# A change to a kernel

A Trainium2 kernel in Tile. Each change is traced through the code before it is run; then its result is given, and at the end why.

## The inputs

From the reference program:

~~~python
D_MODEL = 1024
BATCH = 1
SEQ = 256
DEPTH = 1
MEM_LEN = 256
EPS = 1e-6
CHUNK = 64
SSD_D_INNER = D_MODEL
SSD_HEAD_DIM = 64
SSD_HEADS = SSD_D_INNER // SSD_HEAD_DIM
SSD_GROUPS = 2
SSD_STATE = 128
SSD_CONV = 4
SSD_CONV_CH = SSD_D_INNER + 2 * SSD_GROUPS * SSD_STATE
DT_MIN = 1e-3
DT_MAX = 1e-1
GLA_HEADS = 4
GLA_DK = D_MODEL // 2
GLA_DV = D_MODEL
GLA_HEAD_K = GLA_DK // GLA_HEADS
GLA_HEAD_V = GLA_DV // GLA_HEADS
GLA_GATE_RANK = 16
GLA_TAU = 16.0
XATTN_HEADS = 4
XATTN_HEAD_DIM = D_MODEL // XATTN_HEADS
D_FF = -((-8 * D_MODEL) // (3 * 256)) * 256
IN_SIZES = (SSD_D_INNER, SSD_CONV_CH, SSD_HEADS,
            GLA_DK, GLA_DK, GLA_DV, GLA_DV, GLA_GATE_RANK,
            D_MODEL, D_MODEL)
IN_WIDTH = sum(IN_SIZES)
DEPTH_2 = 2
N_META = 16
N_MIXERS = 2
SB_HEADS = 16
SB_HEAD_DIM = D_MODEL // SB_HEADS
Q_BLOCK = 128
LRU_WIDTH = D_MODEL
LRU_BLOCKS = 8
LRU_BLOCK_DIM = LRU_WIDTH // LRU_BLOCKS
CONV_WIDTH = 4
LRU_C = 8.0
D_FF_2 = 4 * D_MODEL
def setup_inputs(seed=0):
    out = dict(first_inputs(seed))
    for name, value in second_inputs(seed + 1).items():
        if name != "x":
            out[name + "_2"] = value
    return out
def setup_inputs(seed=0):
    import zlib
    import numpy as np
    out = dict(_drawn_inputs(seed))
    spreads = {}
    factors = {'ssd_conv_b': 3.063,
     'ssd_norm': 4.524,
     'gla_b_a': 8.0,
     'gla_norm': 7.939,
     'norm_xattn': 8.0,
     'norm_mem': 8.0,
     'norm_ffn': 3.404,
     'norm_mix_2': 3.08,
     'lru_conv_b_2': 23.107,
     'lru_b_rg_2': 114.941,
     'lru_b_ig_2': 29.187,
     'norm_final_2': 23.511,
     'norm_mlp_2': 4.298}
    for name, (base, spread) in spreads.items():
        noise = np.random.default_rng([zlib.crc32(name.encode()), seed]).standard_normal(out[name].shape)
        drawn = base * np.exp(spread * noise) if base else spread * noise
        out[name] = __import__('jax').numpy.asarray(drawn.astype(out[name].dtype))
    for name, factor in factors.items():
        out[name] = (out[name] * factor).astype(out[name].dtype)
    return out
~~~

## The kernel

This version passes the check below. Parts that the changes do not touch are left out, as marked.

~~~python
from contextlib import ExitStack
import numpy as np
import concourse.bass as bass
from concourse import mybir
F32 = mybir.dt.float32
F32R = mybir.dt.float32r
AF = mybir.ActivationFunctionType
ALU = mybir.AluOpType
AX = mybir.AxisListType
PSUM = bass.MemoryType.PSUM
P = 128
D = 1024
KD = D // P
S = 256
META = 16
T = S + META
# ... lines 17 to 30 left out
VEC = {}
# ... lines 32 to 39 left out
    VEC[_n] = _c
    _c += _w
N_VEC = _c
# ... lines 43 to 48 left out
def constants():
    c = np.zeros((P, N_CON), np.float32)
    i = np.arange(P)
    def put(name, a):
        c[: a.shape[0], CON[name] : CON[name] + a.shape[1]] = a
# ... lines 54 to 58 left out
def selectors():
    i = np.arange(P)
    i2 = np.zeros((P, 16), np.float32)
    i2[:16] = np.eye(16)
    i2[32:48] = np.eye(16)
    def neg(n):
        return np.where(i[:, None] >= np.arange(n)[None, :], NEG, 0.0).astype(np.float32)
    return np.concatenate([i2, neg(144), neg(128), neg(16)], 1)
class Weights:
    def __init__(self, nc, ctx, tc, w, raw=3, parts=5):
        self.nc = nc
        self.w = w
        self.raw_p = ctx.enter_context(tc.tile_pool(name="wraw", bufs=raw))
        self.hi_p = ctx.enter_context(tc.tile_pool(name="whi", bufs=parts))
        self.lo_p = ctx.enter_context(tc.tile_pool(name="wlo", bufs=parts))
        self.ahead_split = parts - 1
        self.ahead_load = parts - 1 + raw
        self.raw = {}
        self.split = {}
        self.loaded = 0
        self.done = 0
        self.order = []
    def load_to(self, n):
        while self.loaded < min(n, N_CHUNKS):
            t = self.raw_p.tile([P, 1024], F32, name="wraw")
# ... lines 84 to 86 left out
    def split_to(self, n):
        while self.done < min(n, N_CHUNKS):
            self.load_to(self.done + 1)
            raw = self.raw.pop(self.done)
            hi = self.hi_p.tile([P, 1024], F32R, name="whi")
            lo = self.lo_p.tile([P, 1024], F32R, name="wlo")
            self.nc.scalar.copy(hi, raw)
            self.nc.vector.tensor_tensor(lo, raw, hi.bitcast(F32), ALU.subtract)
            self.split[self.done] = (hi, lo)
            self.done += 1
    def get(self, *blocks):
        n, c = divmod(len(self.order), 8)
# ... lines 99 to 105 stand in the diff
        s = slice(c * P, (c + len(blocks)) * P)
# ... lines 107 to 132 stand in the diff
    copy = nc.scalar.copy
    tt = nc.vector.tensor_tensor
    ts = nc.vector.tensor_scalar
    stt = nc.vector.scalar_tensor_tensor
    mm = nc.tensor.matmul
    side = Side()
    cp = ctx.enter_context(tc.tile_pool(name="const", bufs=1))
    xs_p = ctx.enter_context(tc.tile_pool(name="xs", bufs=3))
    sm = ctx.enter_context(tc.tile_pool(name="small", bufs=2))
    ps_m = ctx.enter_context(tc.tile_pool(name="ps_m", bufs=4, space=PSUM))
    ps_a = ctx.enter_context(tc.tile_pool(name="ps_a", bufs=4, space=PSUM))
    h = cp.tile([P, KD, T], F32, name="h")
    hR = h[:, :, META:]
    con = cp.tile([P, N_CON], F32, name="con")
    vec = cp.tile([P, N_VEC], F32, name="vec")
    W = Weights(nc, ctx, tc, w)
    nc.sync.dma_start(vec, vecs)
    for k in range(0, KD, 2):
        nc.sync.dma_start(h[:, k : k + 2, META:], xT[:, k : k + 2, :])
        W.load_to(k // 2 + 1)
# ... lines 153 to 156 left out
    def V(name, i=0, rows=slice(0, P)):
        return vec[rows, VEC[name] + i : VEC[name] + i + 1]
    ident = C("ident")
    eps = cp.tile([P, 1], F32, name="eps")
    nc.vector.memset(eps, EPS)
# ... lines 162 to 165 left out
    identR = cp.tile([P, P], F32R, name="identR")
    neg = cp.tile([P, 288], F32R, name="neg")
    def tables(name):
        nc.scalar.preload_act_table_set(name)
    def psum_m():
        return ps_m.tile([P, 512], F32, name="psm")
    def psum_a():
        return ps_a.tile([P, 512], F32, name="psa")
    def show(name, ap):
        if dbg is not None and name in dbg:
            nc.sync.dma_start(dbg[name], ap)
    def flat(ap):
        return ap.rearrange("p a b -> p (a b)")
    class Split:
        def __init__(self, n=T, tiles=KD, pool=None, tag="xs"):
            pool = pool or xs_p
# ... lines 182 to 217 stand in the diff
        mm(ps, lhsT=wl, rhs=xh, start=False, stop=stop)
    def beat():
        if len(W.order) % 4 == 0:
            side.tick()
    def linear(x, cols, evac, n, c0=0, outer=0, mid=None):
        kk = x.hi.shape[1]
        sl = slice(c0, c0 + n)
        groups = [cols[:outer]] if outer else []
        groups += [[c] for c in cols[outer:]]
        i = 0
        for g in groups:
            pss = [psum_m()[:, :n] for _ in g]
# ... lines 230 to 247 stand in the diff
                mm(ps, lhsT=x.hi[:, k, s], rhs=wh, start=k == 0, stop=False)
                mm(ps, lhsT=x.hi[:, k, s], rhs=wl, start=False, stop=False)
                mm(ps, lhsT=x.lo[:, k, s], rhs=wh, start=False, stop=k == KD - 1)
            if k < KD - 1:
                beat()
        for i, ps in enumerate(pss):
            copy(dst[:, i, half * 512 : (half + 1) * 512], ps)
        beat()
    def transpose(ps, src):
        nc.tensor.transpose(ps, src, ident[: src.shape[0], : src.shape[0]])
    def softplus_small(dst, src, temps):
        na, e, u, l, d, q = temps
        stt(na, src, -1.0, src, ALU.mult, ALU.min)
        act(e, na, AF.Exp)
        yield
        ts(u, e, 1.0, None, ALU.add)
        act(l, u, AF.Ln)
        ts(d, u, -1.0, 1e-30, ALU.add, ALU.max)
        nc.vector.reciprocal(d, d)
        yield
        tt(q, l, e, ALU.mult)
        tt(q, q, d, ALU.mult)
        stt(e, u, 1.0, e, ALU.is_equal, ALU.mult)
        tt(q, q, e, ALU.add)
# ... lines 272 to 291 stand in the diff
        def tmp(name, tag="t", bufs=3):
            return wp.tile([P, 260], F32, name=name, tag=tag, bufs=bufs)
        ones512 = p.tile([P, P], F32, name="ones512")
        nc.gpsimd.memset(ones512, 1.0 / 512)
        ones256 = p.tile([P, P], F32, name="ones256")
        nc.gpsimd.memset(ones256, 1.0 / 256)
        hgn = p.tile([P, 2], F32, name="hgn")
# ... lines 299 to 304 left out
        sr = p.tile([P, KD, S], F32, name="sr")
        da = sr[:80, 2, :]
        wa = flat(sr)[:80, :512]
        nc.sync.dma_start(wa[64:80, :], wa2)
# ... lines 309 to 314 stand in the diff
            act(e, b16[:, i, :], AF.Exp, scale=-1.0 / 16)
# ... lines 316 to 327 stand in the diff
        xbc = sp.tile([P, 12, S], F32, name="xbc")
        xt = sp.tile([P, 2, 16, 64], F32, name="xt")
        cb = sp.tile([P, 2, 384], F32, name="cb")
        sz = sp.tile([P, KD, S], F32, name="sz")
        st = sp.tile([48, 384], F32R, name="cst")
        i2 = sp.tile([48, 16], F32R, name="i2")
# ... lines 334 to 347 stand in the diff
            else:
                copy(pad[:, 3 : S + 3], ps)
            convs.append(side.add(conv_rest(i, pad)))
        def conv_rest(i, pad):
            y = tmp("cv", "cv", 2)[:, :S]
            ts(y, pad[:, :S], V("conv_w", i), V("conv_b", i), ALU.mult, ALU.add)
            stt(y, pad[:, 1 : 1 + S], V("conv_w", 12 + i), y, ALU.mult, ALU.add)
            yield
            for j in range(2, 4):
                stt(y, pad[:, j : j + S], V("conv_w", 12 * j + i), y, ALU.mult, ALU.add)
            act(xbc[:, i, :], y, AF.Silu)
        def gates_gen():
            free = [xt.rearrange("p a b c -> p (a b c)")[:48, i * S : (i + 1) * S] for i in range(8)]
            R = cb.rearrange("p a b -> p (a b)")[:16]
            r48 = slice(0, 48)
            v, dt = free[6], free[7]
            ts(v, da[:48], V("dt_bias", 0, r48), None, ALU.add)
            eA = sm.tile([48, 1], F32, name="eA")
            act(eA, V("A_log", 0, r48), AF.Exp)
            yield from softplus_small(dt, v, free[:6])
            yield
            a, msk, cs = free[0], free[1], free[2]
            ts(a, dt, eA, -1.0, ALU.mult, ALU.mult)
# ... lines 371 to 386 left out
        def decay_gen():
            es = []
            for hh in range(4):
                ps = psum_a()[:, :S]
                mm(ps, lhsT=wa[64:80, hh * P : (hh + 1) * P], rhs=da[64:80, :], start=True, stop=True)
                va, e = sz[:, hh, :], sz[:, 4 + hh, :]
                ts(va, ps, V("gla_b_a", hh), None, ALU.add)
                stt(e, va, -1.0, va, ALU.mult, ALU.min)
            yield
            act(flat(sz[:, 4:, :]), flat(sz[:, 4:, :]), AF.Exp)
            yield
            act(flat(sz[:, 4:, :]), flat(sz[:, 4:, :]), AF.Ln, bias=one)
            yield
            msk = tmp("gm")[:, :S]
            nc.gpsimd.memset(msk, 1.0)
            nc.gpsimd.memset(msk.rearrange("p (c l) -> p c l", l=64)[:, :, 0:1], 0.0)
            for hh in range(4):
                va, e = sz[:, hh, :], sz[:, 4 + hh, :]
                stt(va, va, 0.0, e, ALU.min, ALU.subtract)
                nc.vector.tensor_tensor_scan(b16[:, hh, :], msk, va, 0.0, ALU.mult, ALU.add)
                if hh == 1:
                    yield
            bl = b16.rearrange("p a (c l) -> p (a c) l", l=64)[:, :, 63]
            act(dec, bl, AF.Exp, scale=1.0 / 16)
# ... lines 411 to 436 stand in the diff
        def ssd_head():
            for j in range(0, 8, 2):
                for t in range(2):
                    ps = psum_a()
# ... lines 441 to 449 left out
            for g in range(2):
# ... lines 451 to 454 left out
                copy(cb[:, g, P : 2 * P], ps[:, 2 * P : 384])
                copy(cb[:, g, 2 * P :], ps[:, P : 2 * P])
                copy(cb[:, g, :P], ps[:, :P])
                yield
        macc = p.tile([P, 2, S], F32, name="macc")
        ys = Split(S)
        def ssd_pair(j):
# ... lines 462 to 494 left out
            yj = sz[:, j, :]
            t_ = tmp("yy")[:, :S]
            stt(t_, xbc[:, j, :], V("ssd_D", j), yp, ALU.mult, ALU.add)
            tt(yj, t_, yj, ALU.mult)
            yield
            if j % 4 == 0:
                act(macc[:, g, :], yj, AF.Square)
            else:
                t_ = tmp("y2")[:, :S]
                act(t_, yj, AF.Square)
                tt(macc[:, g, :], macc[:, g, :], t_, ALU.add)
        def ssd_norm():
            rs = b16[:, :2, :]
            tables("natural_log_exp_and_others")
            rms(flat(rs), flat(macc), ones512)
            tables("exp_and_others")
            yield
# ... lines 512 to 518 stand in the diff
        for j in range(8):
            side.add(ssd_pair(j))
        rc = [("w_in", OFF["r"] + i * P) for i in range(8)]
        linear(xn, rc, ev_r, S)
        linear(xn, [("w_in", OFF["q"] + i * P) for i in range(4)], ev_q, S)
        linear(xn, [("w_in", OFF["k"] + i * P) for i in range(4)], ev_k, S)
        for half in range(2):
            tok_half(xn, "w_in", OFF["v"] + half * 512, vG, half)
        side.finish()
        side.add(ssd_norm())
        side.finish()
        show("sz", flat(sz))
        ssd.close()
        yg = Split(S)
        def gla_head(hh):
            qd = wp.tile([P, P], F32, name="qd")
            kd = wp.tile([P, P], F32, name="kd")
            nc.vector.tensor_copy(qd[:, :64], qt[:, hh, 128:192])
            ts(qd[:, 64:], qt[:, hh, 192:], dec[:, 4 * hh + 2 : 4 * hh + 3], None, ALU.mult)
            ts(kd[:, :64], kh[:, hh, :64], dec[:, 4 * hh + 1 : 4 * hh + 2], None, ALU.mult)
            nc.vector.tensor_copy(kd[:, 64:], kh[:, hh, 64:128])
            yield
            ps = psum_a()
            mm(ps[:, :P], lhsT=kt[:, hh, :P], rhs=qt[:, hh, :P], start=True, stop=True)
# ... lines 543 to 558 left out
            for c in range(2):
                o = op[:, c * S : (c + 1) * S]
                vc = slice(hh * 256 + c * P, hh * 256 + (c + 1) * P)
# ... lines 562 to 564 left out
            act(b16[:, hh, :], op[:, :S], AF.Square)
            t_ = tmp("o2")[:, :S]
            act(t_, op[:, S:], AF.Square)
            for c in range(2):
                j = 2 * hh + c
                stt(sr[:, j, :], op[:, c * S : (c + 1) * S], hgn[:, c : c + 1], sr[:, j, :], ALU.mult, ALU.mult)
            yield
            tt(b16[:, hh, :], b16[:, hh, :], t_, ALU.add)
        def gla_norm(hp, before=None):
            while before in side.q:
                yield
            rs = macc
            tables("natural_log_exp_and_others")
            rms(flat(rs), flat(b16[:, 2 * hp : 2 * hp + 2, :]), ones256)
            tables("exp_and_others")
            yield
# ... lines 581 to 587 stand in the diff
        kT = mem_p.tile([P, KD, S], F32, name="kTm")
        vM = mem_p.tile([P, 2, D], F32, name="vM")
        nc.sync.dma_start(kT, memT)
        gates_x = ExitStack()
        gp = gates_x.enter_context(tc.tile_pool(name="gates", bufs=1, side="right"))
        gates = gp.tile([P, 16, S], F32, name="gates")
        def ev_gate(i, ps):
            act(gates[:, i, :], ps, AF.Tanh, scale=0.5)
        def mem_norm():
            sq = vM.rearrange("p a b -> p (a b)")
            act(sq, flat(kT), AF.Square)
            yield
            for n in (1024, 512, 256):
                tt(sq[:, :n], sq[:, :n], sq[:, n : 2 * n], ALU.add)
            yield
            rm = sm.tile([P, T], F32, name="rstd", bufs=2)[:, :S]
            tables("natural_log_exp_and_others")
            rms(rm, sq[:, :S], onesD)
            tables("exp_and_others")
            yield
            for k in range(KD):
                stt(kT[:, k, :], kT[:, k, :], V("norm_mem", k), rm, ALU.mult, ALU.mult)
                if k % 2:
                    yield
        for hh in range(4):
            side.add(gla_head(hh))
        side.add(gla_norm(1, side.add(gla_norm(0))))
        side.add(mem_norm())
        gc = [("w_in", OFF["gs"] + i * P) for i in range(16)]
        linear(xn, gc[:13], ev_gate, S)
        side.finish()
        show("sr", flat(sr))
        left.close()
        left = ExitStack()
        p = left.enter_context(tc.tile_pool(name="memx", bufs=1))
        wp = left.enter_context(tc.tile_pool(name="memw", bufs=2))
# ... lines 624 to 630 stand in the diff
        side.finish()
        linear(m, [("w_xkv", i * P) for i in range(8)], lambda i, ps: copy(kT[:, i, :], ps), S)
        tok_half(m, "w_xkv", D, vM, 0)
        mg = Split(S)
        half = {}
        def ev_up(j):
            def ev(i, ps):
                if i == 0:
                    half[0] = wp.tile([P, S], F32, name="m0")
                    stt(half[0], gates[:, j, :], 1.0, ps, ALU.add, ALU.mult)
                else:
# ... lines 642 to 648 stand in the diff
            linear(ys, [("w_up_ssd", j * P)], ev, S)
            linear(yg, [("w_up_gla", j * P)], lambda i, ps: ev(1, ps), S)
        tables("natural_log_exp_and_others")
        n = Split(S)
# ... lines 653 to 660 stand in the diff
        xa = ExitStack()
        p = xa.enter_context(tc.tile_pool(name="xa", bufs=1))
        wp = xa.enter_context(tc.tile_pool(name="xaw", bufs=2))
        qx = p.tile([P, KD, S], F32, name="qx")
        o = Split(S)
        def ev_qx(i, ps):
            tt(qx[:, i, :], ps, rst[1], ALU.mult)
            if i % 2:
                heads.append(side.add(attend(i // 2)))
        def attend(hh):
            pr = wp.tile([P, 2, S], F32, name="pr")
            smx = wp.tile([P, 8], F32, name="smx")
            yield
            ps = psum_a()
            for t in range(2):
                for c in range(2):
                    j = 2 * hh + c
                    mm(
                        ps[:, t * S : (t + 1) * S], lhsT=qx[:, j, t * P : (t + 1) * P], rhs=kT[:, j, :],
# ... lines 680 to 682 left out
            ts(smx[:, 2:4], smx[:, :2], -1.0 / 16, None, ALU.mult)
            yield
            for t in range(2):
                act(
                    pr[:, t, :], ps[:, t * S : (t + 1) * S], AF.Exp, bias=smx[:, 2 + t : 3 + t],
                    scale=1.0 / 16, accum_out=smx[:, 4 + t : 5 + t],
                )
            nc.vector.reciprocal(smx[:, 6:8], smx[:, 4:6])
            for t in range(2):
                ts(pr[:, t, :], pr[:, t, :], smx[:, 6 + t : 7 + t], None, ALU.mult)
# ... lines 693 to 698 left out
            pT = wp.tile([P, 2, S], F32, name="pT")
            copy(flat(pT), ps)
            yield
            while hh >= 2 and not vdone:
                yield
            op = psum_a()
            for c in range(2):
# ... lines 706 to 712 stand in the diff
            rst[1] = mom2.rstd()
        linear(n, [("w_xq", i * P) for i in range(8)], ev_qx, S, outer=3, mid=rstd_x)
        tok_half(m, "w_xkv", D + 512, vM, 1)
        vdone.append(1)
        side.finish(*heads[:3])
        n = Split(S)
# ... lines 719 to 732 stand in the diff
                rst[2] = mom3.rstd()
                tables("silu_and_others")
            def ev_ff(i, ps):
# ... lines 736 to 767 stand in the diff
        with tc.tile_pool(name="sb", bufs=1) as p, tc.tile_pool(name="sbw", bufs=2) as wp:
            vT = p.tile([P, 3, D], F32, name="vT")
            tri = p.tile([P, P], F32R, name="tri")
            nc.vector.tensor_copy(tri, C("trige"))
            ones = p.tile([P, P], F32R, name="ones")
            nc.vector.tensor_copy(ones, one.to_broadcast([P, P]))
            kpad = [p.tile([P, 384], F32, name=f"kpad{i}") for i in range(3)]
            for t_ in kpad:
# ... lines 776 to 781 stand in the diff
                mm(ps, lhsT=onesD, rhs=acc2.acc, start=True, stop=True)
# ... lines 783 to 790 stand in the diff
            def residual():
                for k in range(KD):
                    tt(hR[:, k, :], hR[:, k, :], rf, ALU.mult)
                    yield
            o = Split(T)
            def v_task(i, t_):
                yield
                pt = psum_m()
                for c in range(2):
                    transpose(pt[:, c * P : (c + 1) * P], t_[:, c * P : (c + 1) * P])
                transpose(pt[:16, 256:384], t_[:, 256:])
                f = slice(i * P, (i + 1) * P)
                copy(vT[:, :2, f], pt[:, :256].rearrange("p (a b) -> p a b", b=P))
                copy(vT[:16, 2, f], pt[:16, 256:384])
                vdone.append(i)
            PARTS = ((0, 144, 0, 128, 272), (144, 288, 128, 128, 272), (288, 416, 0, 0, 128), (416, 432, 256, 256, 272))
            def pair(j, q, k):
                z = [psum_a()[:, :432] for _ in range(2)]
                for lo_, hi_, ks, q0, q1 in PARTS:
                    for i in range(2):
                        hp = slice(64 * i, 64 * i + 64)
# ... lines 812 to 826 left out
                hi = wp.tile([P, 2, 432], F32R, name="sphi")
# ... lines 828 to 832 left out
                for i in range(2):
                    last = S_[i][:, :288].rearrange("p (a b) -> p a b", b=144)[:, :, 128:]
                    for s in (hi, lo):
                        mm(S_[i], lhsT=tri, rhs=s[:, i, :], start=s is hi, stop=False)
                        mm(S_[i][:, :144], lhsT=ones, rhs=s[:, i, 144:288], start=False, stop=False)
                        mm(
                            last, lhsT=ones, rhs=s[:, i, 416:].unsqueeze(1).to_broadcast([P, 2, 16]),
                            start=False, stop=s is lo,
# ... lines 841 to 844 left out
                act(flat(e), flat(e), AF.Exp)
                yield
                while j not in vdone:
                    yield
                op = psum_m()[:, :T]
                f = [slice((2 * j + i) * 64, (2 * j + i) * 64 + 64) for i in range(2)]
# ... lines 851 to 853 left out
                for i in range(2):
                    mm(d[i][:, 128:], lhsT=vT[:, 1, f[i]], rhs=e[:, i, 144:288], start=False, stop=False)
                for i in range(2):
# ... lines 857 to 863 stand in the diff
                if c == 0:
                    qk[0] = wp.tile([P, T], F32, name="sq_")
                    stt(qk[0], ps, 0.125, rst[0], ALU.mult, ALU.mult)
                elif c == 1:
# ... lines 868 to 874 stand in the diff
            side.width = 3
            linear(n, cols, ev, T, outer=3, mid=factors)
# ... lines 877 to 883 stand in the diff
        mlp(0, n2, mom2, 0, T, put3)
        show("h5", flat(h))
        with tc.tile_pool(name="lru", bufs=1) as p, tc.tile_pool(name="lruw", bufs=2) as wp:
# ... lines 887 to 891 left out
            def lam_task():
                ts(lam[:, 6, :], vec[:, VEC["lam"] : VEC["lam"] + 8], -1.0, None, ALU.mult)
                yield from softplus_small(c8, lam[:, 6, :], [lam[:, i, :] for i in range(6)])
                ts(nc8, c8, 8.0, None, ALU.mult)
                ts(c8, c8, -8.0, None, ALU.mult)
            rg = p.tile([P, KD, T], F32, name="rg")
            iu = p.tile([P, KD, T], F32, name="iu")
            th = p.tile([P, KD, T], F32, name="th")
            gr = p.tile([P, KD, S], F32, name="gr")
            def rstd():
# ... lines 902 to 913 stand in the diff
                yield
                pr, pi = psum_a()[:, :T], psum_a()[:, :T]
                mm(pr, lhsT=gw[:, i, :], rhs=u, start=True, stop=True)
                mm(pi, lhsT=gw[:, 8 + i, :], rhs=u, start=True, stop=True)
                yield
                act(rg[:, i, :], pr, AF.Sigmoid, bias=V("b_rg", i))
                act(iu[:, i, :], pi, AF.Sigmoid, bias=V("b_ig", i))
                act(th[:, i, :], rg[:, i, :], AF.Tanh, scale=nc8[:, i : i + 1])
                tt(iu[:, i, :], iu[:, i, :], u, ALU.mult)
            def ev_gate(i, ps):
                tt(gr[:, i, :], ps, rst[3][:, META:], ALU.mult)
            y = Split(S)
            def recur():
                tables("exp_and_others")
                for i in range(8):
                    t_ = wp.tile([P, T], F32, name="lt")
                    act(rg[:, i, :], rg[:, i, :], AF.Exp, scale=c8[:, i : i + 1])
                    act(t_, rg[:, i, :], AF.Square)
                    stt(th[:, i, :], t_, 1.0, th[:, i, :], ALU.add, ALU.mult)
                    if i % 2:
                        yield
                tables("sqrt_and_others")
# ... lines 936 to 943 left out
            tables("natural_log_exp_and_others")
            side.add(lam_task())
            side.width = 2
            linear(n3, [("w_lin", D + i * P) for i in range(8)], ev_rec, T, outer=3, mid=rstd)
            side.finish()
            side.add(recur())
            linear(n3, [("w_lin", i * P) for i in range(8)], ev_gate, S, META)
            side.finish()
            tables("gelu_apprx_tanh_and_others")
# ... lines 953 to 980 stand in the diff
                rst[0] = mom.rstd()
# ... lines 982 to 993 stand in the diff
    assert len(W.order) == N_BLOCKS
    return W.order
def layout(i):
    f = np.float32
    def feat(a):
        a = np.asarray(a, f).reshape(-1, a.shape[-1])
        return np.concatenate([r.reshape(-1, P).T for r in a], axis=1)
# ... lines 1001 to 1005 left out
    def tokens(a):
        return np.ascontiguousarray(np.asarray(a, f).T.reshape(KD, P, -1).transpose(1, 0, 2))
    cols = {
        "norm_mix": feat(i["norm_mix"]), "conv_w": feat(i["ssd_conv_w"][0, :, 0, :]),
        "conv_b": feat(i["ssd_conv_b"]), "ssd_D": feat(np.repeat(i["ssd_D"], 64, axis=1)),
        "ssd_norm": feat(i["ssd_norm"]), "gla_b_a": feat(i["gla_b_a"]), "gla_norm": feat(i["gla_norm"]),
        "norm_xattn": feat(i["norm_xattn"]), "norm_mem": feat(i["norm_mem"]), "norm_ffn": feat(i["norm_ffn"]),
        "norm_final": feat(i["norm_final"][None]), "norm_mix_2": feat(i["norm_mix_2"]),
        "norm_mlp_2": feat(i["norm_mlp_2"]), "lconv_w": feat(i["lru_conv_w_2"][0]),
# ... lines 1015 to 1024 left out
def matrices(i):
    w_in = i["w_in"][0]
    dta1 = np.zeros((D, P), np.float32)
# ... lines 1028 to 1053 left out
    for at, (name, r, c) in enumerate(order):
# ... lines 1055 to 1059 left out
~~~

## The check

Each version is built for the chip and then run in the instruction-level simulator with its race detector on. The run must end, and the outputs must be finite and agree with the reference within bounds. A version can fail by a data race, a semaphore race, a deadlock, NaN or inf, wrong values, a read of memory that it has not written, or a refusal by the build. The simulator fills memory that was never written with NaN and refuses most reads of bytes that still belong to an earlier tile. Tile gives a tile its slot at its first write; tiles of one tag take their slots in the order in which the code first writes them, while other ready work may be reordered; a deadlock over slots is found when the kernel is built.

## Change 1, to the kernel above

~~~diff
--- before.py
+++ after.py
@@ -99,7 +99,7 @@
         assert c + len(blocks) <= 8
         if c == 0:
             self.split.pop(n - 1, None)
-            self.split_to(n + 1 + self.ahead_split)
+            self.split_to(min(n + 1 + self.ahead_split, self.done + 2))
             self.load_to(n + 1 + self.ahead_load)
         self.order.extend(blocks)
         hi, lo = self.split[n]
@@ -107,26 +107,39 @@
         return hi[:, s], lo[:, s]
 class Side:
     def __init__(self):
+        self.quick = []
         self.q = []
         self.width = 1
     def add(self, gen):
         self.q.append(gen)
         return gen
-    def step(self, gen):
+    def start(self, gen):
+        if hasattr(gen, "send"):
+            self.quick.append(gen)
+            self.step(self.quick, gen)
+    @staticmethod
+    def step(queue, gen):
         try:
             next(gen)
         except StopIteration:
-            self.q.remove(gen)
+            queue.remove(gen)
     def tick(self):
+        for gen in list(self.quick):
+            self.step(self.quick, gen)
         for gen in self.q[: self.width]:
-            self.step(gen)
+            self.step(self.q, gen)
+    def settle(self):
+        while self.quick:
+            for gen in list(self.quick):
+                self.step(self.quick, gen)
     def finish(self, *gens):
         gens = gens or tuple(self.q)
         while any(g in self.q for g in gens):
             for g in list(self.q):
-                self.step(g)
+                self.step(self.q, g)
                 if g is gens[-1]:
                     break
+        self.settle()
 def body(ctx, tc, w, lruw, vecs, cons, sels, xT, metaT, memT, wa2, out, dbg=None):
     nc = tc.nc
     act = nc.scalar.activation
@@ -182,36 +195,63 @@
             shape = [P, tiles, T if tag == "xs" else n]
             self.hi = pool.tile(shape, F32R, name="sp_hi", tag=tag + "hi")[:, :, :n]
             self.lo = pool.tile(shape, F32R, name="sp_lo", tag=tag + "lo")[:, :, :n]
+            self.late = set(range(tiles))
         def put(self, k, src, scale=None):
             hi, lo = self.hi[:, k, :], self.lo[:, k, :]
             if scale is None:
                 copy(hi, src)
+            else:
+                act(hi, src, AF.Copy, scale=scale)
+            yield
+            if scale is None:
                 tt(lo, src, hi.bitcast(F32), ALU.subtract)
             else:
-                act(hi, src, AF.Copy, scale=scale)
                 stt(lo, src, scale, hi.bitcast(F32), ALU.mult, ALU.subtract)
+            self.late -= set(range(KD * 4)[k]) if isinstance(k, slice) else {k}
+        def need(self, k):
+            if k in self.late:
+                side.settle()
+            assert k not in self.late
     class Moments:
-        def __init__(self, n, tag="acc"):
+        def __init__(self, n):
             self.n = n
-            self.acc = sm.tile([P, T], F32, name="acc", tag=tag, bufs=2 if tag == "acc" else 1)[:, :n]
+            self.acc = sm.tile([P, T], F32, name="acc")[:, :n]
             self.first = True
         def add(self, src):
             if self.first:
                 act(self.acc, src, AF.Square)
                 self.first = False
-            else:
-                sq = sm.tile([P, T], F32, name="sq")[:, : self.n]
-                act(sq, src, AF.Square)
-                tt(self.acc, self.acc, sq, ALU.add)
+                return
+            sq = sm.tile([P, T], F32, name="sq", bufs=3)[:, : self.n]
+            act(sq, src, AF.Square)
+            yield
+            tt(self.acc, self.acc, sq, ALU.add)
         def rstd(self):
+            side.settle()
             out = sm.tile([P, T], F32, name="rstd", bufs=2)[:, : self.n]
             rms(out, self.acc, onesD)
             return out
     def rms(out, acc, ones):
         ps = psum_a()[:, : acc.shape[1]]
         mm(ps, lhsT=ones, rhs=acc, start=True, stop=True)
-        act(out, ps, AF.Ln, bias=eps)
+        root(out, ps, acc)
+    def root(out, ms, t_):
+        act(out, ms, AF.Ln, bias=eps)
         act(out, out, AF.Exp, scale=-0.5)
+        stt(t_, ms, eps, out, ALU.add, ALU.mult)
+        tt(t_, t_, out, ALU.mult)
+        ts(t_, t_, -0.5, 1.5, ALU.mult, ALU.add)
+        tt(out, out, t_, ALU.mult)
+    def both(*gens):
+        gens = list(gens)
+        while gens:
+            for g in list(gens):
+                try:
+                    next(g)
+                except StopIteration:
+                    gens.remove(g)
+            if gens:
+                yield
     def mm3(ps, wh, wl, xh, xl, start, stop):
         mm(ps, lhsT=wh, rhs=xh, start=start, stop=False)
         mm(ps, lhsT=wh, rhs=xl, start=False, stop=False)
@@ -230,18 +270,20 @@
             for k in range(kk):
                 if mid and k == kk - 1 and g is groups[0]:
                     mid()
+                x.need(k)
                 for at, (ps, (name, col)) in enumerate(zip(pss, g)):
                     wh, wl = W.get((name, k * P, col))
                     mm3(ps, wh, wl, x.hi[:, k, sl], x.lo[:, k, sl], k == 0, k == kk - 1)
                     if not (k == kk - 1 and at == len(g) - 1):
                         beat()
             for ps in pss:
-                evac(i, ps)
+                side.start(evac(i, ps))
                 i += 1
             beat()
     def tok_half(x, name, col, dst, half):
         pss = [psum_m() for _ in range(2)]
         for k in range(KD):
+            x.need(k)
             wh, wl = W.get(*[(name, k * P, col + c * P) for c in range(4)])
             for i, ps in enumerate(pss):
                 s = slice(i * P, (i + 1) * P)
@@ -272,20 +314,29 @@
         stt(dst, src, 0.0, q, ALU.max, ALU.add)
     def block1():
         tables("natural_log_exp_and_others")
-        copy(identR, ident)
         x = Split(S)
         mom = Moments(S)
         for k in range(KD):
-            x.put(k, hR[:, k, :], V("norm_mix", k))
-            mom.add(hR[:, k, :])
+            for _ in x.put(k, hR[:, k, :], V("norm_mix", k)):
+                pass
+            if k == 3:
+                W.split_to(1)
         rst = {}
         xn = Split(S)
+        def moments():
+            for k in range(0, KD, 2):
+                yield from both(mom.add(hR[:, k, :]), mom.add(hR[:, k + 1, :]))
+                yield
+        def rstd_0():
+            side.finish()
+            rst[0] = mom.rstd()
+            side.add(normed_x())
         def normed_x():
-            rst[0] = mom.rstd()
             for k in range(KD):
-                t_ = sm.tile([P, T], F32, name="sq")[:, :S]
+                t_ = sm.tile([P, T], F32, name="sq", bufs=3)[:, :S]
                 stt(t_, hR[:, k, :], V("norm_mix", k), rst[0], ALU.mult, ALU.mult)
-                xn.put(k, t_)
+                side.start(xn.put(k, t_))
+                yield
         left = ExitStack()
         p = left.enter_context(tc.tile_pool(name="gla", bufs=1))
         wp = left.enter_context(tc.tile_pool(name="mixw", bufs=2))
@@ -309,6 +360,7 @@
         def ev_q(i, ps):
             e = tmp("eq")[:, :S]
             act(e, b16[:, i, :], AF.Exp, scale=1.0 / 16)
+            yield
             stt(qt[:, i, :], ps, 128.0 ** -0.5, e, ALU.mult, ALU.mult)
         def ev_k(i, ps):
             e = tmp("ek")[:, :S]
@@ -316,12 +368,15 @@
             eh = tmp("eh")[:, :S]
             bc = b16[:, i, :].rearrange("p (c l) -> p c l", l=64)
             tt(eh.rearrange("p (c l) -> p c l", l=64), bc[:, :, 63:64].to_broadcast([P, 4, 64]), bc, ALU.subtract)
+            yield
             act(eh, eh, AF.Exp, scale=1.0 / 16)
             tt(kt[:, i, :], ps, e, ALU.mult)
+            yield
             tt(kh[:, i, :], ps, eh, ALU.mult)
         def ev_r(i, ps):
             t_ = tmp("rt")[:, :S]
             act(t_, ps, AF.Tanh, scale=0.5)
+            yield
             stt(sr[:, i, :], t_, 1.0, ps, ALU.add, ALU.mult)
         ssd = ExitStack()
         sp = ssd.enter_context(tc.tile_pool(name="ssd", bufs=1))
@@ -334,14 +389,17 @@
         colT = sp.tile([P, 80], F32, name="colT")
         sel = xt.rearrange("p a b c -> p (a b c)")[:, :304]
         nc.sync.dma_start(sel, sels)
-        nc.vector.tensor_copy(i2, sel[:48, :16])
-        nc.vector.tensor_copy(neg, sel[:, 16:])
-        nc.vector.tensor_scalar(hgn, vec[:, VEC["gla_norm"] : VEC["gla_norm"] + 2], 0.5, None, ALU.mult)
-        convs = []
+        def prepare():
+            copy(i2, sel[:48, :16])
+            copy(neg, sel[:, 16:])
+            copy(identR, ident)
+            ts(hgn, vec[:, VEC["gla_norm"] : VEC["gla_norm"] + 2], 0.5, None, ALU.mult)
+            yield
+        convs, CONVS = [], 3
         def conv(i, ps, deferred=False):
-            while sum(g in side.q for g in convs) > 0:
+            while sum(g in side.q for g in convs) > CONVS - 1:
                 side.tick()
-            pad = tmp("pad", "pad", 2)
+            pad = tmp("pad", "pad", CONVS)
             nc.gpsimd.memset(pad[:, :3], 0.0)
             if deferred:
                 tt(pad[:, 3 : S + 3], ps, rst[0], ALU.mult)
@@ -411,26 +469,25 @@
         def head(i, ps):
             if i == 0:
                 tt(da, ps[:80], rst[0][:80], ALU.mult)
+                side.add(prepare())
+                side.add(decay_gen())
                 side.add(gates_gen())
-                side.add(decay_gen())
-                side.width = 2
-                side.tick()
             else:
-                conv(7 + i, ps, True)
+                conv(xo[i - 1], ps, True)
         def ev_z(i, ps):
             act(sz[:, i, :], ps, AF.Silu)
+        xo = [8, 9, 10, 11, 0, 1]
         xc = [("w_in", OFF["xbc"] + i * P) for i in range(12)]
         zc = [("w_in", OFF["z"] + i * P) for i in range(8)]
-        linear(x, [("dta1", 0)] + xc[8:10], head, S, outer=3, mid=normed_x)
-        linear(xn, xc[10:], lambda i, ps: conv(10 + i, ps), S)
+        side.add(moments())
+        side.width = 2
+        linear(x, [("dta1", 0)] + [xc[i] for i in xo], head, S, outer=3, mid=rstd_0)
+        side.finish()
+        tables("silu_and_others")
         for i in range(8):
-            linear(xn, [xc[i]], lambda _, ps: conv(i, ps), S)
-            if i == 1:
-                side.finish()
-                tables("silu_and_others")
-            if i >= 2:
-                linear(xn, [zc[i - 2]], lambda _, ps: ev_z(i - 2, ps), S)
-        linear(xn, zc[6:], lambda i, ps: ev_z(6 + i, ps), S)
+            if i < 6:
+                linear(xn, [xc[2 + i]], lambda _, ps: conv(2 + i, ps), S)
+            linear(xn, [zc[i]], lambda _, ps: ev_z(i, ps), S)
         side.finish()
         show("xbc", flat(xbc))
         tables("exp_and_others")
@@ -512,7 +569,7 @@
             for j in range(0, 8, 2):
                 for i in range(j, j + 2):
                     stt(sz[:, i, :], sz[:, i, :], V("ssd_norm", i), rs[:, i // 4, :], ALU.mult, ALU.mult)
-                ys.put(slice(j, j + 2), sz[:, j : j + 2, :])
+                side.start(ys.put(slice(j, j + 2), sz[:, j : j + 2, :]))
                 yield
         side.width = 2
         first = side.add(ssd_head())
@@ -581,7 +638,7 @@
             for hh in range(2 * hp, 2 * hp + 2):
                 s2 = sr[:, 2 * hh : 2 * hh + 2, :]
                 tt(s2, s2, rs[:, hh % 2, :].unsqueeze(1).to_broadcast([P, 2, S]), ALU.mult)
-                yg.put(slice(2 * hh, 2 * hh + 2), s2)
+                side.start(yg.put(slice(2 * hh, 2 * hh + 2), s2))
                 yield
         right = ExitStack()
         mem_p = right.enter_context(tc.tile_pool(name="memkv", bufs=1, side="right"))
@@ -624,7 +681,7 @@
         m = Split(S, KD, p, "mem")
         def mem_split():
             for k in range(0, KD, 4):
-                m.put(slice(k, k + 4), kT[:, k : k + 4, :])
+                yield from m.put(slice(k, k + 4), kT[:, k : k + 4, :])
                 yield
         side.add(mem_split())
         linear(xn, gc[13:], lambda i, ps: ev_gate(13 + i, ps), S)
@@ -642,7 +699,8 @@
                     m1 = wp.tile([P, S], F32, name="m1")
                     stt(m1, gates[:, 8 + j, :], 1.0, ps, ALU.add, ALU.mult)
                     tt(m1, m1, half[0], ALU.add)
-                    mg.put(j, m1)
+                    yield
+                    yield from mg.put(j, m1)
             return ev
         for j in range(8):
             ev = ev_up(j)
@@ -653,8 +711,8 @@
         mom2 = Moments(S)
         def ev_o(i, ps):
             stt(hR[:, i, :], ps, 0.5, hR[:, i, :], ALU.mult, ALU.add)
-            n.put(i, hR[:, i, :], V("norm_xattn", i))
-            mom2.add(hR[:, i, :])
+            yield
+            yield from both(n.put(i, hR[:, i, :], V("norm_xattn", i)), mom2.add(hR[:, i, :]))
         linear(mg, [("w_o", i * P) for i in range(8)], ev_o, S, outer=3)
         show("h1", flat(h))
         gates_x.close()
@@ -706,7 +764,8 @@
                 vc = slice(hh * 256 + c * P, hh * 256 + (c + 1) * P)
                 for mt_ in range(2):
                     mm(op[:, c * S : (c + 1) * S], lhsT=vM[:, mt_, vc], rhs=pT[:, mt_, :], start=mt_ == 0, stop=mt_ == 1)
-            o.put(slice(2 * hh, 2 * hh + 2), op.rearrange("p (a b) -> p a b", b=S))
+            yield
+            yield from o.put(slice(2 * hh, 2 * hh + 2), op.rearrange("p (a b) -> p a b", b=S))
         heads, vdone = [], []
         side.width = 2
         def rstd_x():
@@ -719,14 +778,14 @@
         mom3 = Moments(S)
         def ev_xo(i, ps):
             tt(hR[:, i, :], ps, hR[:, i, :], ALU.add)
-            n.put(i, hR[:, i, :], V("norm_ffn", i))
-            mom3.add(hR[:, i, :])
+            yield
+            yield from both(n.put(i, hR[:, i, :], V("norm_ffn", i)), mom3.add(hR[:, i, :]))
         linear(o, [("w_xo", i * P) for i in range(8)], ev_xo, S, outer=3, mid=side.finish)
         show("h2", flat(h))
         xa.close()
         left.close()
         right.close()
-        with tc.tile_pool(name="ff", bufs=1) as p, tc.tile_pool(name="ffw", bufs=2) as wp:
+        with tc.tile_pool(name="ff", bufs=1) as p, tc.tile_pool(name="ffw", bufs=4) as wp:
             hid = Split(S, FF // P, p, "hid")
             keep = {}
             def rstd_f():
@@ -736,32 +795,38 @@
                 t_ = wp.tile([P, S], F32, name="gg" if i % 2 == 0 else "uu")
                 tt(t_, ps, rst[2], ALU.mult)
                 if i % 2 == 0:
+                    keep[0] = t_
+                    yield
                     act(t_, t_, AF.Silu)
-                    keep[0] = t_
                 else:
-                    tt(t_, t_, keep[0], ALU.mult)
-                    hid.put(i // 2, t_)
+                    g = keep[0]
+                    yield
+                    tt(t_, t_, g, ALU.mult)
+                    yield
+                    yield from hid.put(i // 2, t_)
             cols = []
             for i in range(FF // P):
                 cols += [("w_ffn_in", i * P), ("w_ffn_in", FF + i * P)]
             linear(n, cols, ev_ff, S, outer=3, mid=rstd_f)
             tables("natural_log_exp_and_others")
-            n, acc, acc2 = Split(T), Moments(S), Moments(T, "acc2")
+            n, acc, acc2 = Split(T), Moments(S), Moments(T)
             def ev_fo(i, ps):
                 hk = hR[:, i, :]
                 tt(hk, ps, hk, ALU.add)
-                acc.add(hk)
+                yield
+                first = acc.add(hk)
+                for _ in first:
+                    break
                 act(hk, hk, AF.Copy, scale=V("norm_final", i))
-                n.put(i, h[:, i, :], V("norm_mix_2", i))
-                acc2.add(h[:, i, :])
+                yield from both(first, n.put(i, h[:, i, :], V("norm_mix_2", i)), acc2.add(h[:, i, :]))
             linear(hid, [("w_ffn_out", i * P) for i in range(8)], ev_fo, S, outer=3)
         return n, acc, acc2
     def normed(gain, i0):
         n = Split(T)
         mom = Moments(T)
         def put(k):
-            n.put(k, h[:, k, :], V(gain, i0 + k))
-            mom.add(h[:, k, :])
+            yield
+            yield from both(n.put(k, h[:, k, :], V(gain, i0 + k)), mom.add(h[:, k, :]))
         return n, mom, put
     def block2(n, acc, acc2):
         rst = {}
@@ -776,6 +841,7 @@
                 nc.gpsimd.memset(t_[:, T:], 0.0)
             rf = p.tile([P, S], F32, name="rf")
             def factors():
+                side.settle()
                 rms(rf, acc.acc, onesD)
                 r = sm.tile([P, T], F32, name="rstd", bufs=2)
                 ps = psum_a()[:, :T]
@@ -783,8 +849,9 @@
                 nc.vector.tensor_copy(r, ps)
                 for _ in range(2):
                     tt(r[:, META:], r[:, META:], rf, ALU.mult)
-                act(r, r, AF.Ln, bias=eps)
-                act(r, r, AF.Exp, scale=-0.5)
+                f = sm.tile([P, T], F32, name="rstd", bufs=2)
+                root(f, r, acc2.acc)
+                r = f
                 tt(r[:, META:], r[:, META:], rf, ALU.mult)
                 rst[0] = r
                 side.add(residual())
@@ -857,7 +924,8 @@
                     mm(d[i][:, 256:], lhsT=vT[:16, 2, f[i]], rhs=e[:16, i, 416:], start=False, stop=True)
                 for i in range(2):
                     mm(d[i][:, :128], lhsT=vT[:, 0, f[i]], rhs=e[:, i, 288:416], start=True, stop=True)
-                o.put(j, op)
+                yield
+                yield from o.put(j, op)
             qk, vdone = {}, []
             def ev(i, ps):
                 j, c = divmod(i, 3)
@@ -868,7 +936,7 @@
                     tt(kpad[j % 3][:, :T], ps, rst[0], ALU.mult)
                     side.add(pair(j, qk[0], kpad[j % 3]))
                 else:
-                    t_ = wp.tile([P, T], F32, name="vf")
+                    t_ = wp.tile([P, T], F32, name="vf", bufs=3)
                     tt(t_, ps, rst[0], ALU.mult)
                     side.add(v_task(j, t_))
             cols = [("w_qkv", c * D + j * P) for j in range(8) for c in range(3)]
@@ -877,7 +945,7 @@
             n2, mom2, put2 = normed("norm_mlp_2", 0)
             def ev_so(i, ps):
                 tt(h[:, i, :], ps, h[:, i, :], ALU.add)
-                put2(i)
+                yield from put2(i)
             linear(o, [("w_so", i * P) for i in range(8)], ev_so, T, outer=3, mid=side.finish)
         show("h4", flat(h))
         n3, mom3, put3 = normed("norm_mix_2", 8)
@@ -902,12 +970,12 @@
                 rst[3] = mom3.rstd()
                 tables("sigmoid_and_others")
             def ev_rec(i, ps):
-                pad = wp.tile([P, T + 3], F32, name="lpad", bufs=3)
+                pad = wp.tile([P, T + 3], F32, name="lpad", bufs=4)
                 nc.gpsimd.memset(pad[:, :3], 0.0)
                 tt(pad[:, 3:], ps, rst[3], ALU.mult)
                 side.add(rec(i, pad))
             def rec(i, pad):
-                u = wp.tile([P, T], F32, name="u", bufs=3)
+                u = wp.tile([P, T], F32, name="u", bufs=4)
                 ts(u, pad[:, :T], V("lconv_w", i), V("lconv_b", i), ALU.mult, ALU.add)
                 for j in range(1, 4):
                     stt(u, pad[:, j : j + T], V("lconv_w", 8 * j + i), u, ALU.mult, ALU.add)
@@ -953,28 +1021,34 @@
             for i in range(0, 8, 2):
                 act(flat(gr[:, i : i + 2, :]), flat(gr[:, i : i + 2, :]), AF.Gelu_apprx_tanh)
                 tt(gr[:, i : i + 2, :], iu[:, i : i + 2, META:], gr[:, i : i + 2, :], ALU.mult)
-                y.put(slice(i, i + 2), gr[:, i : i + 2, :])
+                for _ in y.put(slice(i, i + 2), gr[:, i : i + 2, :]):
+                    pass
             tables("natural_log_exp_and_others")
             n4 = Split(S)
             mom4 = Moments(S)
             def ev_lo(i, ps):
                 tt(hR[:, i, :], ps, hR[:, i, :], ALU.add)
-                n4.put(i, hR[:, i, :], V("norm_mlp_2", 8 + i))
-                mom4.add(hR[:, i, :])
+                yield
+                yield from both(n4.put(i, hR[:, i, :], V("norm_mlp_2", 8 + i)), mom4.add(hR[:, i, :]))
             linear(y, [("w_lout", i * P) for i in range(8)], ev_lo, S, outer=3)
         show("h6", flat(h))
         mom5 = Moments(S)
         def last(i):
-            mom5.add(hR[:, i, :])
+            yield
+            g = mom5.add(hR[:, i, :])
+            for _ in g:
+                break
             act(hR[:, i, :], hR[:, i, :], AF.Copy, scale=V("norm_final_2", i))
+            yield from g
         mlp(1, n4, mom4, META, S, last)
+        side.settle()
         r_ = mom5.rstd()
         ot = xs_p.tile([P, KD, T], F32, name="ot", tag="xshi")[:, :, :S]
         for k in range(0, KD, 2):
             tt(ot[:, k : k + 2, :], hR[:, k : k + 2, :], r_.unsqueeze(1).to_broadcast([P, 2, S]), ALU.mult)
             nc.sync.dma_start(out[k * P : (k + 2) * P, :].rearrange("(a p) t -> p a t", p=P), ot[:, k : k + 2, :])
     def mlp(li, n, mom, c0, cnt, after):
-        with tc.tile_pool(name=f"mlp{li}", bufs=1) as p, tc.tile_pool(name="mlpw", bufs=2) as wp:
+        with tc.tile_pool(name=f"mlp{li}", bufs=1) as p, tc.tile_pool(name="mlpw", bufs=4) as wp:
             hid = Split(cnt, FF2 // P, p, "hid2")
             rst = {}
             def rstd():
@@ -982,12 +1056,13 @@
             def ev_up(i, ps):
                 t_ = wp.tile([P, T], F32, name="mr")[:, :cnt]
                 stt(t_, ps, 0.0, rst[0], ALU.max, ALU.mult)
+                yield
                 act(t_, t_, AF.Square)
-                hid.put(i, t_)
+                yield from hid.put(i, t_)
             linear(n, [(f"mlp_up{li}", i * P) for i in range(FF2 // P)], ev_up, cnt, outer=3, mid=rstd)
             def ev_dn(i, ps):
                 tt(h[:, i, c0 : c0 + cnt], ps, h[:, i, c0 : c0 + cnt], ALU.add)
-                after(i)
+                yield from after(i)
             linear(hid, [(f"mlp_dn{li}", i * P) for i in range(8)], ev_dn, cnt, outer=3)
     with tc.manual_schedule():
         block2(*block1())
~~~

### Trace

1. Hunks in order.
- `get` caps splitting at `self.done + 2`, touching whi/wlo (5 slots) and wraw (3).
- `Side` gains `quick`, `start` and `settle`.
- `put` and `Moments.add` become generators. `late`/`need` are added, `sq` goes to 3 bufs, and `acc2` joins tag acc (2 bufs).
- `root` adds a Newton step that overwrites acc.
- `linear` starts evacuations as generators, and both consumers call `need`.
- block1: `moments`, `rstd_0`, `normed_x` and `prepare`; pad goes to 3; decay runs before gates; the columns are reordered.
- ev_q/k/r, up, o, xo, ff, fo, so, rec, lo, dn and `last` are staged. ffw/mlpw have 4 bufs, vf 3, and lpad/u 4.

2. Does splitting stay ahead of `self.split[n]`? `W.split_to(1)` leaves done=1. At n=0 it is min(5,3)=3, n=1 min(6,5)=5, n=2 min(7,7)=7, n=3 min(8,9)=8, then n+5. Live pairs are at most n..n+4, which is five of five slots.

3. Raw slots: at n=0 `load_to(8)` leaves raws 3..7 unsplit, with three slots. Is that a slot deadlock? Raw 6 waits for the split of raw 3 and raw 7 for raw 4, both issued at n=1. That split needs only raws 3 and 4, whose slots came from raws 0 and 1, already split. The body's init already calls `load_to(4)` before any split, the same forward wait. Raw 8 waits at n=1 for raw 5, split at n=2. No cycle appears in the printed lines; the load's own queue is left out.

4. Block count: old 3+2+8+8=21 columns, new 7+6+8=21, so `N_BLOCKS` holds. `conv(xo[i - 1])` maps i=1..6 to 8,9,10,11,0,1, matching the columns. These come from unnormalised x and are multiplied by rst[0], which `rstd_0` makes before the first evacuation.

5. `sel` aliases xt's first 304 columns, which are also free[0] and free[1] of `gates_gen`. Can gates overwrite it first? `side.add(prepare())` precedes decay and gates in q, and its copies all occur in its first step. The read comes first.

6. Convs: up to three stand in q, but tag cv has two slots and `finish` steps every entry. Could three y tiles be live? conv 11 drains until conv 8 is done. After that every group gives two ticks and a conv needs two steps. At the last add, q=[c0, c1]; the closing tick starts both. `finish` then ends both, so at most two y are live. Pads: a count of at most 2 before adding gives 3 of 3. In the xc/z loop four ticks separate convs.

7. `finish` does not step quick inside its loop. `normed_x` takes one `sq` per step and its lo half sits in quick, so four such steps inside `finish` would exceed three slots. `normed_x` needs 9 steps at the head of q. The drain for conv 11 cannot reach a conv until both width-2 slots have passed prepare and decay, and five more ticks follow before `finish`. Ticks run quick first, so one `sq` is live.

8. `sq` elsewhere: ev_fo's group of three. e0 squares straight into both accs. e1 takes a sq, `both` adds it, then acc2 takes one. e2 does likewise. The peak is 2 or 3, within three. The `break` leaves `first` suspended and resumable, before hk is scaled. In `ev_o`, e1 and e2 hold two.

9. `root`: y=exp(-0.5 ln(ms+eps)), t=(ms+eps)·y·y, y·(1.5-0.5t), a correct refinement. `stt` takes one PSUM input. acc is dead after the matmul; b16, macc and vM scratch likewise. In `factors`, r and f take both rstd slots and rst[2] is dead. acc and acc2 fill tag acc after mom3's last use.

10. Does `assert k not in self.late` fire for o in w_xo? Head 3 is in q, not quick. It reaches the vdone wait during tok_half (eight ticks). `finish(*heads[:3])` breaks before it. Remaining: the matmul step, hi, lo. With outer=3, ticks fall at blocks 4, 8 and 12; `need(6)` comes after block 18. k=7 follows `mid`. Tiles 0..5 are finished.

11. PSUM in block2: `op` from psum_m is now held over three steps, while w_so holds three pss of four slots. Ticks per j are six. With about six yields before op (some left out), pair 6 starts its op two ticks before the end of qkv and is through its lo half at or before w_so's first tick. v_task 7 takes `pt` at that tick: 3+1. Pair 7 cannot take op before `vdone` has 7; it is then 3+1 again. Two more hidden yields would make five live. The lines are left out, so that margin stays open, though the visible stages suggest six or seven. `need(6)` is satisfied several ticks later.

12. Other held PSUM: ev_k reads ps in steps 2 and 3, at the closing tick and the next group's block 4, so two are live from one `linear` group to the next, and three of four where `tok_half` follows. Their tag t tiles: e and eh start together, e goes at once, eh one tick later; three slots hold. m1 and mr (three of four) free within two ticks. gg/uu: g is captured before the yield, and the Silu stands earlier in quick than the product.

13. Pools closing with pending generators: ssd and left close after `finish`, which settles. ff and mlp temporaries are settled by `hid.need` on the last tile. Pending ev_o, ev_xo, ev_so and ev_lo touch only h, xs and small tiles. `range(32)` covers hid2's 32 indices. mom readers settle in `rstd`, and `factors` settles before residual is added.

14. Space: the mlp phase sums to roughly 201 KB of about 208 KiB. The mix phase grows by one 1,040-byte pad, while `sm` nets zero. Its total cannot be formed, as several tiles are left out.

15. Weighing: no printed line fails. The riskiest new access is `op` held while w_so fills psum_m, closed by `while j not in vdone` and the tick count of step 11. The remaining risks are a slot deadlock there and space in the mix phase. The forecast is a pass.

Verdict before the run: it passes the check (chance of passing: 77 in 100).

### Result

The version passed the check.

## Why change 1 passed

A near version deadlocked:

~~~text
DeadlockException: Deadlock detected!
Tile wraw_8815 (needed by I-8816, InstDMACopy from kernel.py::84) is waiting for a slot of tag 'wraw' (without tag= or offset=, a tile's tag is its name) of pool 'wraw' (bufs=3); all of that tag's slots are held by wraw_8701, wraw_8733, wraw_8763.
Tile mr_8802 (needed by I-8803, InstTensorScalarPtr from kernel.py::1058) is waiting for a slot of tag 'mr' (without tag= or offset=, a tile's tag is its name) of pool 'mlpw' (bufs=2); all of that tag's slots are held by mr_8798, mr_8800.
[cut]
~~~

From that version to this one:

~~~diff
--- before.py
+++ after.py
@@ -786,5 +786,5 @@
         left.close()
         right.close()
-        with tc.tile_pool(name="ff", bufs=1) as p, tc.tile_pool(name="ffw", bufs=2) as wp:
+        with tc.tile_pool(name="ff", bufs=1) as p, tc.tile_pool(name="ffw", bufs=4) as wp:
             hid = Split(S, FF // P, p, "hid")
             keep = {}
@@ -937,5 +937,5 @@
                     side.add(pair(j, qk[0], kpad[j % 3]))
                 else:
-                    t_ = wp.tile([P, T], F32, name="vf")
+                    t_ = wp.tile([P, T], F32, name="vf", bufs=3)
                     tt(t_, ps, rst[0], ALU.mult)
                     side.add(v_task(j, t_))
@@ -971,10 +971,10 @@
                 tables("sigmoid_and_others")
             def ev_rec(i, ps):
-                pad = wp.tile([P, T + 3], F32, name="lpad", bufs=3)
+                pad = wp.tile([P, T + 3], F32, name="lpad", bufs=4)
                 nc.gpsimd.memset(pad[:, :3], 0.0)
                 tt(pad[:, 3:], ps, rst[3], ALU.mult)
                 side.add(rec(i, pad))
             def rec(i, pad):
-                u = wp.tile([P, T], F32, name="u", bufs=3)
+                u = wp.tile([P, T], F32, name="u", bufs=4)
                 ts(u, pad[:, :T], V("lconv_w", i), V("lconv_b", i), ALU.mult, ALU.add)
                 for j in range(1, 4):
@@ -1049,5 +1049,5 @@
             nc.sync.dma_start(out[k * P : (k + 2) * P, :].rearrange("(a p) t -> p a t", p=P), ot[:, k : k + 2, :])
     def mlp(li, n, mom, c0, cnt, after):
-        with tc.tile_pool(name=f"mlp{li}", bufs=1) as p, tc.tile_pool(name="mlpw", bufs=2) as wp:
+        with tc.tile_pool(name=f"mlp{li}", bufs=1) as p, tc.tile_pool(name="mlpw", bufs=4) as wp:
             hid = Split(cnt, FF2 // P, p, "hid2")
             rst = {}
~~~

The easiest place to break is the first group of `linear` in `mlp`. With `outer=3`, `side.start(evac(i, ps))` runs three times with no tick between. Each call makes an `mr` tile and writes it with `stt(t_, ps, 0.0, rst[0], ALU.max, ALU.mult)`. Its last reader is the `tt(lo, src, ...)` of `put`, two steps later. Three `mr` tiles are therefore live together.

`name="mlpw", bufs=4` leaves one slot over. The group ends on block 24, so `beat()` ticks (Square and hi copy). The tick at the next group's block 4 issues the lo subtractions, before the next `mr`.

The near version had `bufs=2`. Its message shows `mr_8802`, wanted by I-8803, waiting while `mr_8798` and `mr_8800` hold both slots. The third `stt` stands ahead of the subtractions that free them, on the same Vector queue, so the order cannot complete. The wait of `wraw_8815` likely follows: splits that free its slots need the Vector queue too.

The deciding rule comes from the message and the code: where a tag's first writes and the earliest tile's last reader stand in a fixed order on the same queue, the tag needs as many slots as it has tiles live together before that reader is issued. In the old kernel `hid.put(i, t_)` finished inside each evacuation, so two slots sufficed.

On a chip. No chip run of this version is shown, and a pass in the simulator leaves that open.

The trace in hindsight. The deciding step is 12: "mr (three of four)", freed "within two ticks"; it gives the count in a clause without naming the three starts that cause it. The ranking in step 15 puts a PSUM wait first instead.

Step 12 is false where it says "e goes at once": `e` is read by `tt(kt[:, i, :], ps, e, ALU.mult)` after the first yield, so it is held to the closing tick and `eh` to the next group's block 4. Two of three slots still hold. Step 1 is false where it lists `rec` among the staged evacuations: the diff gives `ev_rec` no yield and only raises `lpad` and `u` to four slots.

Steps 11 and 14 rested on left-out lines. The result settles both doubts for this build: `op` in `psum_m` causes no deadlock, and the mix phase fits.

To carry over. When an evacuation is split by yields and started for a whole group at once, count each tag's tiles that are live together at each first write, beginning with the widest group, and compare with `bufs`.
